# A change to a kernel

A Trainium2 kernel in raw Bass. Each change is traced through the code before it is run; then its result is given, and at the end why.

## The inputs

From the reference program:

~~~python
D_MODEL = 1024
BATCH = 1
SEQ = 512
DEPTH = 1
N_META = 16
ATT_HEADS = 8
ATT_KV_HEADS = 2
ATT_HEAD_DIM = 64
ATT_REP = ATT_HEADS // ATT_KV_HEADS
WINDOW = 128
BLOCK = 128
GLA_HEADS = 4
GLA_DK = 64
GLA_DV = 128
GLA_RANK = 16
GLA_TAU = 16.0
GLA_CHUNK = 64
N_DIR = 2
ATT_WIDTH = ATT_HEADS * ATT_HEAD_DIM
ATT_KV_WIDTH = ATT_KV_HEADS * ATT_HEAD_DIM
GLA_QK_WIDTH = GLA_HEADS * GLA_DK
GLA_WIDTH = GLA_HEADS * GLA_DV
MIX_WIDTH = ATT_WIDTH + GLA_WIDTH
PROJ_WIDTHS = (ATT_WIDTH, ATT_KV_WIDTH, ATT_KV_WIDTH, GLA_QK_WIDTH, GLA_QK_WIDTH, GLA_WIDTH, GLA_WIDTH, N_DIR * GLA_RANK)
IN_WIDTH = sum(PROJ_WIDTHS)
SPLIT_POINTS = tuple(int(v) for v in np.cumsum(PROJ_WIDTHS)[:-1])
D_FF = 2816
LN_EPS = 1e-5
DN_ALPHA = (2.0 * DEPTH) ** 0.25
DN_BETA = (8.0 * DEPTH) ** -0.25
kernel_name = "hymba_swa_gla_macaron_deepnorm_encoder"
_drawn_inputs = setup_inputs
def setup_inputs(seed: int = 0) -> dict:
    key = jax.random.key(seed)
    ks = jax.random.split(key, 24)
    nrm = jax.random.normal
    f32 = jnp.float32
    def gain(k, shape):
        return 1.0 + 0.02 * nrm(k, shape, f32)
    def small(k, shape, s=0.02):
        return s * nrm(k, shape, f32)
    return {
        'x': nrm(ks[0], (BATCH, SEQ, D_MODEL), f32),
        'meta_tokens': nrm(ks[1], (N_META, D_MODEL), f32),
        'ln_in_g': gain(ks[2], (D_MODEL,)),
        'ln_in_b': small(ks[3], (D_MODEL,)),
        'ffn1_ln_g': gain(ks[4], (DEPTH, D_MODEL)),
        'ffn1_ln_b': small(ks[5], (DEPTH, D_MODEL)),
        'ffn1_w_gate': nrm(ks[6], (DEPTH, D_MODEL, D_FF), f32) * D_MODEL ** -0.5,
        'ffn1_w_up': nrm(ks[7], (DEPTH, D_MODEL, D_FF), f32) * D_MODEL ** -0.5,
        'ffn1_w_down': nrm(ks[8], (DEPTH, D_FF, D_MODEL), f32) * (D_FF ** -0.5 * DN_BETA),
        'w_in': nrm(ks[9], (DEPTH, D_MODEL, IN_WIDTH), f32) * D_MODEL ** -0.5,
        'attn_sink': small(ks[10], (DEPTH, ATT_HEADS), 0.5),
        'gla_gate_w2': nrm(ks[11], (DEPTH, N_DIR, GLA_RANK, GLA_QK_WIDTH), f32) * GLA_RANK ** -0.5,
        'gla_gate_b': small(ks[12], (DEPTH, N_DIR, GLA_QK_WIDTH), 0.1),
        'gla_norm_g': gain(ks[13], (DEPTH, GLA_DV)),
        'w_out': nrm(ks[14], (DEPTH, MIX_WIDTH, D_MODEL), f32) * (MIX_WIDTH ** -0.5 * DN_BETA),
        'mix_ln_g': gain(ks[15], (DEPTH, D_MODEL)),
        'mix_ln_b': small(ks[16], (DEPTH, D_MODEL)),
        'ffn2_w_gate': nrm(ks[17], (DEPTH, D_MODEL, D_FF), f32) * D_MODEL ** -0.5,
        'ffn2_w_up': nrm(ks[18], (DEPTH, D_MODEL, D_FF), f32) * D_MODEL ** -0.5,
        'ffn2_w_down': nrm(ks[19], (DEPTH, D_FF, D_MODEL), f32) * (D_FF ** -0.5 * DN_BETA),
        'ffn2_ln_g': gain(ks[20], (DEPTH, D_MODEL)),
        'ffn2_ln_b': small(ks[21], (DEPTH, D_MODEL)),
    }
def setup_inputs(seed=0):
    import zlib
    import numpy as np
    out = dict(_drawn_inputs(seed))
    spreads = {}
    factors = {'attn_sink': 25.626,
     'gla_gate_b': 6.229,
     'gla_norm_g': 23.912,
     'mix_ln_g': 2.828,
     'mix_ln_b': 2.817,
     'ffn2_ln_g': 8.71,
     'ffn2_ln_b': 8.111}
    for name, (base, spread) in spreads.items():
        noise = np.random.default_rng([zlib.crc32(name.encode()), seed]).standard_normal(out[name].shape)
        drawn = base * np.exp(spread * noise) if base else spread * noise
        out[name] = __import__('jax').numpy.asarray(drawn.astype(out[name].dtype))
    for name, factor in factors.items():
        out[name] = (out[name] * factor).astype(out[name].dtype)
    return out
~~~

## The kernel

This version passes the check below. Parts that the changes do not touch are left out, as marked.

~~~python
from contextlib import ExitStack
import numpy as np
import concourse.bass as bass
from concourse import mybir
F32 = mybir.dt.float32
F16 = mybir.dt.float16
I32 = mybir.dt.int32
ALU = mybir.AluOpType
ACT = mybir.ActivationFunctionType
AX = mybir.AxisListType
LARGEST = bass.bass_isa.ReduceOp.max
P = 128
D_MODEL, SEQ, N_META = 1024, 512, 16
T = SEQ + N_META
HALF = T // 2
KD = D_MODEL // P
D_FF = 2816
KF = D_FF // P
HEADS, GROUPS, DH = 8, 2, 64
REP = HEADS // GROUPS
WINDOW = BLOCK = 128
NB = SEQ // BLOCK
G_HEADS, DK, DV, RANK, TAU = 4, 64, 128, 16, 16.0
N_DIR = 2
PAIRS = G_HEADS * DK // P
CH = 88
NCH = T // CH
MID = CH // 2
EPS = 1e-5
ALPHA = 2.0 ** 0.25
NEG = -1e30
EXP_LIMIT = 40.0 * TAU
SINK_COL = N_META
KEYS = T + 1
S_MID = N_META + 1 + 3 * BLOCK
S_END = N_META + 1 + 2 * BLOCK
S_META = N_META + 1 + BLOCK
MROW = 32
C_G = [0, 16, 32, 48]
C_B = [8, 24, 40, 56]
C_NORM = 64
C_GATE = 65
C_SINK = 69
C_SINKM = C_SINK + HEADS
N_PAR = C_SINKM + GROUPS
N_GU, N_DN = KF, KD
IN_COLS = [N_DIR * RANK + 2 * P] + [2 * P] * 8
N_IN, N_OUT = len(IN_COLS), KD // 2
GU = [0, N_GU + N_DN + N_IN + N_OUT]
DN = [GU[0] + N_GU, GU[1] + N_GU]
IN0 = DN[0] + N_DN
OUT0 = IN0 + N_IN
GU_COLS = 2 * KD * P
DN_COLS = KF * P
OUT_COLS = KD * 2 * P
SLOT = DN_COLS
N_CONST = 7
PRODUCTS = ((0, 0), (0, 1), (1, 0))
EXP_MASK = 0x7F800000
EXP_ONE = float(1 << 23)
EXP_TOP = 14
XF_GU, XF_IN, XF_INQ, XF_FOUND = [0, 2], 1, 3, 4
KF_A = KF - 2
HID, HID_B, MIX = [0, 3], [1, 4], 2
N_FOUND = 5
N_XF = XF_FOUND + N_FOUND
SHIFT_TILES = [4, 6, 4, 6]
SHIFT_SUMS = [sum(n - 1 for n in SHIFT_TILES[:L]) for L in range(5)]
HI_BESIDE = [0, 9, 18]
LO_BESIDE = [0, 8, 16]
B_STEPS = 9
def slopes():
    return [2.0 ** (-8.0 * (i + 1) / HEADS) for i in range(HEADS)]
def build(nc, xT, params, rel_mid, rel_first, bias_meta, ident_in, masks_in, reset_in, w2_in,
          gate, up, down, w_in, w_out, out):
    with ExitStack() as ctx:
        def sb(name, shape, dt=F32):
            return ctx.enter_context(nc.sbuf_tensor(name, shape, dt))
        def sem(name):
            return ctx.enter_context(nc.semaphore(name))
        PS = ctx.enter_context(nc.psum_tensor("PS", [P, 8, 512], F32))
        H = sb("H", [P, KD, T])
        X = sb("X", [P, KD, T])
        xs = sb("xs", [P, 2, KD, T], F16)
        stage = sb("stage", [P, 2, SLOT])
# ... lines 86 to 131 left out
        def part(pool, shape):
            buf, start, size = pools[pool]
            n = int(np.prod(shape[1:]))
            pools[pool][1] += n
            assert start + n <= size, (pool, start, n, size)
            ap = buf[0:shape[0], start:start + n]
            if len(shape) == 2:
                return ap
            names = "abcd"[:len(shape) - 1]
            return ap.rearrange(f"p ({' '.join(names)}) -> p {' '.join(names)}",
                                **{n: s for n, s in zip(names, shape[1:])})
# ... lines 143 to 152 left out
        V = part("X", [P, PAIRS, N_DIR, T])
# ... lines 154 to 169 left out
        PT = part("X", [P, GROUPS, 4, REP * BLOCK])
# ... lines 171 to 174 left out
        N_UNIT = 1 + NB * REP
# ... lines 176 to 178 left out
        def score_buf(n):
            return (scores, scores2)[n // 2 % 2].rearrange("p (a t) -> p a t", a=2)[:, n % 2, :]
# ... lines 181 to 225 left out
        res_ready_b = sem("res_ready_b")
# ... lines 227 to 275 left out
        def halves(ap):
            return ap.rearrange("p (h c) -> p h c", h=2)
        def pair(bank, rows=P):
            return PS[0:rows, bank:bank + 2, 0:HALF]
        def w_view(slot, part, kt, cols):
            return wsp[:, slot, part, 0:kt * cols].rearrange("p (k n) -> p k n", k=kt)
        Z = N_DIR * RANK
        TILES = ([("z", 0, 0, 0)] + [("g", i, i // 2, (Z if i < 2 else 0) + P * (i % 2)) for i in range(G_HEADS)]
# ... lines 284 to 286 left out
        LAST_OF = [max(n for n, t in enumerate(TILES) if t[2] == c) for c in range(N_IN)]
        GATES = [(j, d) for j in range(PAIRS) for d in range(N_DIR)]
        GATES_AFTER = {0: [0], 1: [1], 2: [2], 3: [3]}
        DECAYS_AT = {6: 0, 7: 1}
        UNITS = [(-1, 0)] + [(n, j) for n in range(NB) for j in range(REP)]
        def unit_keys(n):
            blocks = [0] if n < 0 else [b for b in (n - 1, n, n + 1) if 0 <= b < NB]
            lo, hi = SINK_COL + 1 + BLOCK * blocks[0], SINK_COL + 1 + BLOCK * (blocks[-1] + 1)
            runs = [(0, hi)] if blocks[0] == 0 else [(0, SINK_COL + 1), (lo, hi)]
            return runs, blocks
        def chunk(ap, c):
            return ap[..., CH * c:CH * (c + 1)]
        def unit_cols(u):
            return sum(hi - lo for lo, hi in unit_keys(UNITS[u][0])[0])
        def gate_col(q):
            j, d = GATES[q]
            return PAIRS * d + j
        x_sum, sq_sum = std, rstd
        delta, delta_sq = tmp_a[:, 0, :], tmp_a[:, 1, :]
        def add_tile(vector, engine, L, n):
            if n > 1:
                engine.wait_ge(x_summed, SHIFT_SUMS[L] + n - 1)
            vector.tensor_tensor(x_sum[:, :], X[:, 0, :] if n == 1 else x_sum[:, :], X[:, n, :], ALU.add).then_inc(x_summed, 1)
        block = ctx.enter_context(nc.Block())
        @block.sync
        def _(sp):
            def load_gu(f, m, slot):
                sp.dma_start(stage[:, slot, 0:KD * P], gate[f][m]).then_inc(w_loaded[slot], 16)
                sp.dma_start(stage[:, slot, KD * P:GU_COLS], up[f][m]).then_inc(w_loaded[slot], 16)
            def load_halves(src, slot, cols):
                h = cols // 2
                sp.dma_start(stage[:, slot, 0:h], src[:, 0:h]).then_inc(w_loaded[slot], 16)
                sp.dma_start(stage[:, slot, h:cols], src[:, h:cols]).then_inc(w_loaded[slot], 16)
# ... lines 320 to 322 left out
            for f in range(2):
                for m in range(2):
                    if f:
                        sp.wait_ge(w_ready, GU[f] + m - 1)
                    load_gu(f, m, (GU[f] + m) % 2)
                with sp.Fori(0, (N_GU - 2) // 2) as i:
                    for t in range(2):
                        sp.wait_ge(w_ready, GU[f] + 1 + t + 2 * i)
                        load_gu(f, 2 * i + 2 + t, (GU[f] + t) % 2)
                with sp.Fori(0, N_DN // 2) as i:
                    for t in range(2):
                        sp.wait_ge(w_ready, DN[f] - 1 + t + 2 * i)
                        load_halves(down[f][2 * i + t], (DN[f] + t) % 2, DN_COLS)
                if f == 0:
# ... lines 337 to 347 left out
        def _(pe):
            def shift_mean(L):
                pe.wait_ge(x_summed, SHIFT_SUMS[L + 1])
                for h in range(2):
                    mm = nc.tensor.matmul(PS[:, 6 + h, 0:HALF], ones[:, :], x_sum[:, h * HALF:(h + 1) * HALF], start=True, stop=True)
                mm.then_inc(mean_ready, 1)
# ... lines 354 to 371 left out
            def squares(L, src, first):
                if first:
                    pe.wait_ge(sq_summed, (KD - 2) * (L + 1))
                for h in range(2):
                    mm = nc.tensor.matmul(PS[:, 4 + h, 0:HALF], ones[:, :], src[:, h * HALF:(h + 1) * HALF],
                                          start=first, stop=not first)
                return mm
            def gu_tile(c, slot, m, s, f, first=False):
                pe.wait_ge(w_ready, c + 1)
                pe.wait_ge(hid_done, KF * f + m + 1)
                for g, k in [(g, k) for k in range(KD) for g in range(2)] if first else [(g, k) for g in range(2) for k in range(KD)]:
                    if first and g == 0:
                        pe.wait_ge(x_ready, 2 * KD * f + k + 1)
                    for wp, xp in PRODUCTS:
                        w = wsp[:, slot, wp, (g * KD + k) * P:(g * KD + k + 1) * P]
                        for h in range(2):
                            mm = nc.tensor.matmul(PS[:, 4 * s + 2 * g + h, 0:HALF], w, xs[:, xp, k, h * HALF:(h + 1) * HALF],
                                                  start=k == 0 and wp + xp == 0, stop=k == KD - 1 and wp == 1)
                mm.then_inc(gu_ready, 1)
            def res_tile(r, s, w, src, kt, k_sem=None, k0=0, norm=None, split_at=None, before_b=None):
                pe.wait_ge(res_done, r + 1)
                for k in range(kt):
# ... lines 394 to 402 left out
                    for wp, xp in PRODUCTS:
                        for h in range(2):
                            mm = nc.tensor.matmul(PS[:, 4 * b + 2 * s + h, 0:HALF], w(wp, k), src(xp, k)[:, h * HALF:(h + 1) * HALF],
                                                  start=k in (0, split_at) and wp + xp == 0,
                                                  stop=k + 1 in (kt, split_at) and wp == 1)
                mm.then_inc(res_ready if split_at is None else res_ready_b, 1)
            def ffn(f):
                for m in range(2):
# ... lines 411 to 414 left out
                def down_tile(c, slot, r, s, first=False, norm=None, before_b=None):
                    pe.wait_ge(w_ready, c + 1)
                    res_tile(r, s, lambda p, k: wsp[:, slot, p, k * P:(k + 1) * P], lambda p, k: hid_s[:, k, p, :], KF,
                             hs_ready if first else None, KF * f, norm, KF_A, before_b)
# ... lines 419 to 425 left out
                L = 2 * f + 1
# ... lines 427 to 449 left out
                def products(dst, cols, lhs_is_x, h=None):
                    for k in range(KD):
                        for wp, xp in PRODUCTS:
                            w = w_view(ci % 2, wp, KD, IN_COLS[c])[:, k, col:col + cols[0]]
                            x = xs[:, xp, k, cols[1]:cols[2]]
                            mm = nc.tensor.matmul(dst, x if lhs_is_x else w, w if lhs_is_x else x,
                                                  start=k == 0 and wp + xp == 0, stop=k == KD - 1 and wp == 1)
                    return mm
# ... lines 458 to 470 left out
            def gates(q):
                j, d = GATES[q]
                if q == 0:
                    pe.wait_ge(const_loaded, 16 * N_CONST)
                    pe.wait_ge(proj_done, 2 + 1)
                if q >= 2:
                    pe.wait_ge(gate_abs, q - 1)
                    pe.wait_ge(gate_min, q - 1)
                for h in range(2):
                    mm = nc.tensor.matmul(PS[:, 4 + 2 * (q % 2) + h, 0:HALF], w2[:, d, j * P:(j + 1) * P],
                                          zT[:, h * HALF:(h + 1) * HALF], start=True, stop=True)
                mm.then_inc(gate_ready, 1)
# ... lines 483 to 547 left out
            def gla_norm():
                for h in range(G_HEADS):
                    pe.wait_ge(o_sq, h + 1)
                    if h == 0:
                        pe.wait_ge(kx_done, PAIRS * NCH // 2)
                        pe.wait_ge(st_done, 2 * PAIRS * (NCH - 1))
                    if h >= 2:
                        pe.wait_ge(o_std, h - 1)
                    for x in range(2):
                        mm = nc.tensor.matmul(PS[:, 4 + 2 * (h % 2) + x, 0:HALF], ones_dv[:, :],
                                              tmp_a[:, h % 2, x * HALF:(x + 1) * HALF], start=True, stop=True)
                    mm.then_inc(o_ssum, 1)
# ... lines 560 to 594 left out
            def att_values(n):
# ... lines 596 to 602 left out
                for g in range(GROUPS):
                    dst = PS[DH * g:DH * (g + 1), 6 + (n + 1) % 2, 0:cols]
                    c = slice(DH * g, DH * (g + 1))
                    nc.tensor.matmul(dst, av[0:N_META, 0, c], PT[0:N_META, g, 0, 0:cols], start=True, stop=False)
                    for i, b in enumerate(blocks):
                        mm = nc.tensor.matmul(dst, av[:, 1 + b, c], PT[:, g, i + 1, 0:cols],
                                              start=False, stop=i == len(blocks) - 1)
# ... lines 610 to 628 left out
            for u in range(len(UNITS)):
                att_transposes(u)
                if u + 2 < len(UNITS):
                    att_scores(u + 2)
                if u == 0 or UNITS[u][1] == REP - 1:
                    att_values(UNITS[u][0])
            for n in range(KD):
# ... lines 636 to 643 left out
        def _(act):
# ... lines 645 to 652 left out
            def square(L, k):
                if L and k >= SHIFT_TILES[L]:
                    act.wait_ge(res_done, 2 + KD * (L - 1) + k + 1)
                else:
                    act.wait_ge(centred, KD * L + k + 1)
                if k >= 2:
                    act.wait_ge(sq_summed, (KD - 2) * L + max(1, k - 2))
                nc.scalar.activation(tmp_b[:, k % 2, :], X[:, k, :], ACT.Square).then_inc(squared, 1)
            def layer_norm(L):
# ... lines 662 to 670 left out
                for k in range(KD):
# ... lines 672 to 674 left out
                    if L < 3:
                        if L == 0 and k == 0:
                            act.wait_ge(b_step, B_STEPS)
                        nc.scalar.activation(xs[:, 0, k, :], X[:, k, :], ACT.Identity, scale=par_s[:, C_G[L] + k:C_G[L] + k + 1],
                                             bias=par_s[:, C_B[L] + k:C_B[L] + k + 1]).then_inc(x_hi, 1)
            def split_hi(c, slot, cols):
                act.wait_ge(w_scale, 4 * c + 3)
                nc.scalar.activation(wsp[:, slot, 0, 0:cols], stage[:, slot, 0:cols], ACT.Copy,
                                     scale=wscale[:, slot:slot + 1]).then_inc(w_hi, 1)
            def silu_tile(c, slot, m, s, f):
                act.wait_ge(gu_ready, KF * f + m + 1)
                act.wait_ge(out_scale, c + 1)
                nc.scalar.activation(halves(tmp_a[:, s, :]), pair(4 * s), ACT.Silu,
                                     scale=oscale[:, slot:slot + 1]).then_inc(silu_ready, 1)
            def ffn(f):
                with act.Fori(0, (N_GU - 2) // 2) as i:
                    for t in range(2):
                        c, slot = GU[f] + t + 2 * i, (GU[f] + t) % 2
                        split_hi(c + 1, 1 - slot, GU_COLS)
                        silu_tile(c, slot, 2 * i + t, t, f)
                def hidden_hi(first, last):
                    for m in range(first, last):
                        i = HID[f] if m < KF_A else HID_B[f]
                        if m in (0, KF_A):
                            act.wait_ge(h_step, 4 * i + 3)
                            act.wait_ge(hid_done, 2 + KF * f + (KF_A if m == 0 else KF))
                        if m >= 2:
                            act.wait_ge(hs_ready, KF * f + m - 1)
                        nc.scalar.activation(hid_s[:, m, 0, :], hid[:, m + 2, :], ACT.Copy,
                                             scale=hscale[:, i:i + 1]).then_inc(hs_hi, 1)
                for n, m in enumerate((KF_A, KF_A + 1)):
                    c = GU[f] + m
                    split_hi(c + 1, (c + 1) % 2, GU_COLS if m < KF - 1 else DN_COLS)
                    hidden_hi(HI_BESIDE[n], HI_BESIDE[n + 1])
                    silu_tile(c, c % 2, m, m % 2, f)
                hidden_hi(HI_BESIDE[2], KF)
                L = 2 * f + 1
                for q in range(N_DN):
                    c = DN[f] + q + 1
                    if q < N_DN - 1 or f == 0:
                        if q:
                            act.wait_ge(res_ready_b, KD * f + q)
                        split_hi(c, c % 2, DN_COLS if q < N_DN - 1 else KD * IN_COLS[0])
                    if q >= SHIFT_TILES[L]:
                        for k in range(0 if q == SHIFT_TILES[L] else q, q + 1):
                            square(L, k)
            def proj_out(n):
                kind, i, c, _ = TILES[n]
                bank = 2 * (n % 2)
                slot = (IN0 + c) % 2
                back = oscale[:, slot:slot + 1]
                def out(dst, src, func=ACT.Copy):
                    return nc.scalar.activation(dst, src, func, scale=back[0:src.shape[0]])
                act.wait_ge(proj_ready, n + 1)
                act.wait_ge(out_scale, IN0 + c + 1)
                if kind == "z":
                    last = out(halves(zT), pair(bank, Z))
# ... lines 732 to 745 left out
            def gates(q):
                act.wait_ge(gate_ready, q + 1)
                if q >= 2:
                    act.wait_ge(log_gate, q - 1)
                ln = tmp_a[:, q % 2, :]
                nc.scalar.activation(halves(ln), pair(4 + 2 * (q % 2)), ACT.Abs,
                                     bias=par[:, C_GATE + gate_col(q):C_GATE + gate_col(q) + 1]).then_inc(gate_abs, 1)
                act.wait_ge(gate_abs, q + 1)
                nc.scalar.activation(ln, ln, ACT.Exp, scale=-1.0).then_inc(gate_exp, 1)
                act.wait_ge(gate_exp, q + 1)
                nc.scalar.activation(ln, ln, ACT.Ln, bias=1.0).then_inc(gate_ln, 1)
# ... lines 757 to 772 left out
            def gla(j):
                for cc in range(NCH // 2):
                    n = j * (NCH // 2) + cc
                    act.wait_ge(kx_ready, n + 1)
                    nc.scalar.activation(kxT[:, 2 * cc:2 * cc + 2, :],
                                         PS[0:CH, 4 + n % 2, :].rearrange("p (s n) -> p s n", s=2), ACT.Copy).then_inc(kx_done, 1)
                for c in range(NCH):
                    n = j * NCH + c
                    act.wait_ge(o_ready, n + 1)
                    nc.scalar.activation(chunk(gO[:, 2 * j:2 * j + 2, :], c),
                                         PS[:, 4 + 2 * (n % 2):6 + 2 * (n % 2), 0:CH],
                                         ACT.Copy).then_inc(o_done, 1)
            def gla_norm():
                act.wait_ge(o_done, PAIRS * NCH)
                for h in range(G_HEADS):
                    if h >= 2:
                        act.wait_ge(o_ssum, h - 1)
                        act.wait_ge(o_rstd, h - 1)
                    nc.scalar.activation(tmp_a[:, h % 2, :], gO[:, h, :], ACT.Square).then_inc(o_sq, 1)
                    act.wait_ge(o_ssum, h + 1)
                    nc.scalar.activation(halves(tmp_b[:, h % 2, :]), pair(4 + 2 * (h % 2)), ACT.Sqrt,
                                         bias=eps[:, 0:1]).then_inc(o_std, 1)
            def att_exp(u):
                cols = unit_cols(u)
                for g in range(GROUPS):
                    i = 2 * u + g
                    act.wait_ge(s_max, i + 1)
                    p = score_buf(i)[:, 0:cols]
                    nc.scalar.activation(p, p, ACT.Exp, scale=-1.0, bias=smin[:, i:i + 1],
                                         accum_out=ssum[:, i:i + 1]).then_inc(p_exp, 1)
            def att_copy(u):
                n, j = UNITS[u]
                k = len(unit_keys(n)[1]) + 1
                act.wait_ge(pt_ready, 2 * u + 1)
                if n < 0:
                    act.wait_ge(o_final, G_HEADS)
                if n >= 0:
                    act.wait_ge(att_ready, n + 1)
                nc.scalar.activation(PT[:, 0, 0:k, j * P:(j + 1) * P],
                                     PS[:, 4, 0:k * P].rearrange("p (k n) -> p k n", n=P), ACT.Copy).then_inc(pt_act, 1)
            for k in range(KD):
                square(0, k)
                if k == 3:
                    split_hi(0, 0, GU_COLS)
            layer_norm(0)
            ffn(0)
            layer_norm(1)
            for n in range(len(TILES)):
                if n == 0 or n - 1 in LAST_OF:
                    c = IN0 + TILES[n][2] + 1
                    split_hi(c, c % 2, KD * 2 * P)
                    for q in GATES_AFTER.get(TILES[n][2] - 1, []):
                        gates(q)
# ... lines 826 to 841 left out
            for n in range(N_OUT):
                c = OUT0 + n + 1
                if n:
                    act.wait_ge(res_ready, KD + 2 * n)
                split_hi(c, c % 2, OUT_COLS if n < N_OUT - 1 else GU_COLS)
                if 2 * n >= SHIFT_TILES[2]:
                    for k in range(0 if 2 * n == SHIFT_TILES[2] else 2 * n, 2 * n + 2):
# ... lines 849 to 853 left out
        def _(dve):
            def centre(L):
                dve.wait_ge(mean_ready, L + 1)
                for k in range(KD):
                    x = halves((X if L == 0 or k < SHIFT_TILES[L] else H)[:, k, :])
                    nc.vector.scalar_tensor_tensor(x, pair(6), -float(KD) / SHIFT_TILES[L], x, ALU.mult, ALU.add).then_inc(centred, 1)
            def layer_norm(L):
# ... lines 861 to 867 left out
                def split_lo(k):
                    dve.wait_ge(x_hi, KD * L + k + 1)
                    nc.vector.scalar_tensor_tensor(xs[:, 1, k, :], H[:, k, :], xscale[:, L:L + 1], xs[:, 0, k, :],
                                                   ALU.mult, ALU.subtract).then_inc(x_ready, 1)
                for k in range(KD):
# ... lines 873 to 876 left out
                    nc.vector.tensor_tensor(X[:, k, :], X[:, k, :], rstd[:, :], ALU.mult).then_inc(normed, 1)
                    if k >= 2 and L < 3:
                        split_lo(k - 2)
                if L < 3:
                    split_lo(KD - 2)
                    split_lo(KD - 1)
            def scale_of(largest, e, neg, scale, inv, signal, at):
                nc.vector.tensor_scalar(e, largest.bitcast(I32), EXP_MASK, None, ALU.bitwise_and).then_inc(signal, 1)
                dve.wait_ge(signal, at + 1)
                nc.vector.tensor_scalar(neg, e, (EXP_TOP + 1) * EXP_ONE, -1.0, ALU.max, ALU.mult).then_inc(signal, 1)
                dve.wait_ge(signal, at + 2)
                nc.vector.tensor_scalar(scale.bitcast(I32), neg, (2 * 127 + EXP_TOP) * EXP_ONE, None, ALU.add).then_inc(signal, 1)
                nc.vector.tensor_scalar(inv.bitcast(I32), neg, -1.0, -EXP_TOP * EXP_ONE, ALU.mult, ALU.add).then_inc(signal, 1)
            def hidden_max(m):
                nc.vector.tensor_reduce(hmax[:, :].unsqueeze(2)[:, m, :], hid[:, m + 2, :], AX.X, ALU.max,
                                        apply_absolute_value=True).then_inc(h_max, 1)
            def chunk_max(c, slot, half_c, cols, tile=None, tile_at=0):
                one = slice(slot, slot + 1)
                if tile is not None:
                    dve.wait_ge(hid_done, 2 + tile_at + tile + 1)
                dve.wait_ge(w_loaded[slot], 32 * half_c + 32)
                nc.vector.tensor_reduce(cmax[:, one], stage[:, slot, 0:cols], AX.X, ALU.max,
                                        apply_absolute_value=True).then_inc(w_max, 1)
                if tile is not None:
                    hidden_max(tile)
            def split(c, slot, cols, xf=None, used=None):
                one = slice(slot, slot + 1)
                dve.wait_ge(w_all, c + 1)
                scale_of(call[:, one], cexp[:, one], cneg[:, one], wscale[:, one], winv[:, one], w_scale, 4 * c)
                if used is not None:
                    dve.wait_ge(proj_done, used)
                if xf is not None:
                    out_scale_of(c, slot, xf)
                dve.wait_ge(w_hi, c + 1)
                nc.vector.scalar_tensor_tensor(wsp[:, slot, 1, 0:cols], stage[:, slot, 0:cols], wscale[:, one],
                                               wsp[:, slot, 0, 0:cols], ALU.mult, ALU.subtract).then_inc(w_ready, 1)
            def out_scale_of(c, slot, xf):
                dve.wait_ge(w_scale, 4 * c + 4)
                nc.vector.tensor_tensor(oscale[:, slot:slot + 1], winv[:, slot:slot + 1], xinv[:, xf:xf + 1],
                                        ALU.mult).then_inc(out_scale, 1)
            def hidden_tile(m, slot, s, f):
                dve.wait_ge(silu_ready, KF * f + m + 1)
                nc.vector.scalar_tensor_tensor(halves(hid[:, m + 2, :]), pair(4 * s + 2), oscale[:, slot:slot + 1],
                                               halves(tmp_a[:, s, :]), ALU.mult, ALU.mult).then_inc(hid_done, 1)
            def residual_tile(n, s, r, slot, r_b=None):
                dve.wait_ge(res_ready, r + 1)
                sum_a = nc.vector.scalar_tensor_tensor(halves(X[:, n, :]), pair(2 * s), oscale[:, slot:slot + 1], halves(H[:, n, :]),
                                                       ALU.mult, ALU.add)
                if r_b is None:
                    sum_a.then_inc(res_done, 1)
                else:
                    sum_a.then_inc(res_a, 1)
                    dve.wait_ge(res_a, r_b + 1)
                    dve.wait_ge(res_ready_b, r_b + 1)
                    nc.vector.scalar_tensor_tensor(halves(X[:, n, :]), pair(4 + 2 * s), oscale_b[:, slot:slot + 1],
                                                   halves(X[:, n, :]), ALU.mult, ALU.add).then_inc(res_done, 1)
            def back_scale(i, share):
                one = slice(i, i + 1)
                dve.wait_ge(h_all, i + 1)
                scale_of(hall[:, one], hexp[:, one], hneg[:, one], hscale[:, one], hinv[:, one], h_step, 4 * i)
                dve.wait_ge(h_step, 4 * i + 4)
                nc.vector.tensor_scalar(xinv[:, XF_FOUND + i:XF_FOUND + i + 1], hinv[:, one], share, None, ALU.mult).then_inc(xf_done, 1)
            def ffn(f):
                def step(m):
                    c = GU[f] + m
                    last = m == KF - 1
                    cols = DN_COLS if last else GU_COLS
                    if m:
                        chunk_max(c + 1, (c + 1) % 2, (c + 1) // 2, cols, m - 1, KF * f)
                    split(c + 1, (c + 1) % 2, cols, None if last else XF_GU[f])
                    hidden_tile(m, c % 2, m % 2, f)
                def largest_hidden(i, first, last, reductions):
                    dve.wait_ge(h_max, (KF + 2) * f + last + reductions)
                    nc.vector.tensor_reduce(hm[:, i:i + 1], hmax[:, first:last], AX.X, ALU.max).then_inc(h_max, 1)
                def hidden_lo(first, last):
                    for m in range(first, last):
                        i = HID[f] if m < KF_A else HID_B[f]
                        dve.wait_ge(hs_hi, KF * f + m + 1)
                        nc.vector.scalar_tensor_tensor(hid_s[:, m, 1, :], hid[:, m + 2, :], hscale[:, i:i + 1], hid_s[:, m, 0, :],
                                                       ALU.mult, ALU.subtract).then_inc(hs_ready, 1)
                step(0)
                step(1)
                with dve.Fori(0, (N_GU - 4) // 2) as i:
                    for t in range(2):
                        m, c, slot = 2 + t + 2 * i, GU[f] + 2 + t + 2 * i, (GU[f] + t) % 2
                        chunk_max(c + 1, 1 - slot, (GU[f] + t + 3) // 2 + i, GU_COLS, m - 1, KF * f)
                        split(c + 1, 1 - slot, GU_COLS, XF_GU[f])
                        hidden_tile(m, slot, t, f)
                for n, m in enumerate((KF_A, KF_A + 1)):
                    c = GU[f] + m
                    cols = GU_COLS if n == 0 else DN_COLS
                    chunk_max(c + 1, (c + 1) % 2, (c + 1) // 2, cols, m - 1, KF * f)
                    if n == 0:
                        largest_hidden(HID[f], 0, KF_A, 0)
                    split(c + 1, (c + 1) % 2, cols, XF_GU[f] if n == 0 else None)
                    if n == 0:
                        back_scale(HID[f], 0.5 / ALPHA)
                    hidden_lo(LO_BESIDE[n], LO_BESIDE[n + 1])
                    hidden_tile(m, c % 2, m % 2, f)
                dve.wait_ge(hid_done, 2 + KF * (f + 1))
                hidden_max(KF - 1)
                largest_hidden(HID_B[f], KF_A, KF, 1)
                hidden_lo(LO_BESIDE[2], KF_A)
                back_scale(HID_B[f], 0.5 / ALPHA)
                hidden_lo(KF_A, KF)
                dve.wait_ge(xf_done, HID_B[f] + 1)
                for q in range(N_DN):
                    c = DN[f] + q
                    out_scale_of(c, c % 2, XF_FOUND + HID[f])
                    nc.vector.tensor_tensor(oscale_b[:, c % 2:c % 2 + 1], winv[:, c % 2:c % 2 + 1],
                                            xinv[:, XF_FOUND + HID_B[f]:XF_FOUND + HID_B[f] + 1],
                                            ALU.mult).then_inc(out_scale_b, 1)
                    if q < N_DN - 1 or f == 0:
                        cols, xf = (DN_COLS, None) if q < N_DN - 1 else (KD * IN_COLS[0], XF_IN)
                        chunk_max(c + 1, (c + 1) % 2, (c + 1) // 2, cols)
                        split(c + 1, (c + 1) % 2, cols, xf)
                    if q == SHIFT_TILES[2 * f + 1]:
                        centre(2 * f + 1)
                        dve.wait_ge(centred, KD * (2 * f + 2))
                    dve.wait_ge(out_scale, c + 1)
                    dve.wait_ge(out_scale_b, KD * f + q + 1)
                    residual_tile(q, q % 2, 2 * KD * f + q, c % 2, KD * f + q)
            def gates(q):
                j, d = GATES[q]
                v = V[:, j, d, :]
                lg = tmp_b[:, q % 2, :]
                dve.wait_ge(gate_abs, q + 1)
                nc.vector.tensor_scalar(halves(lg), pair(4 + 2 * (q % 2)), par[:, C_GATE + gate_col(q):C_GATE + gate_col(q) + 1],
# ... lines 1005 to 1030 left out
            def decayed(j, d):
                    q = N_DIR * j + d
                    dve.wait_ge(dec_exp, 4 * q + 1)
                    nc.vector.tensor_tensor(q_in[:, d, :], q_in[:, d, :], gqT[:, j, :], ALU.mult).then_inc(dec_dve, 1)
                    dve.wait_ge(dec_exp, 4 * q + 2)
                    nc.vector.tensor_tensor(k_in[:, d, :], k_in[:, d, :], gkT[:, j, :], ALU.mult).then_inc(dec_dve, 1)
# ... lines 1037 to 1068 left out
            def gla_norm():
                dve.wait_ge(o_done, PAIRS * NCH)
                for h in range(G_HEADS):
                    r = (std, rstd)[h % 2]
                    nc.vector.scalar_tensor_tensor(tmp_g[:, h % 2, :], gO[:, h, :], par[:, C_NORM:C_NORM + 1], sg[:, h, :],
                                                   ALU.mult, ALU.mult).then_inc(o_gated, 1)
                    dve.wait_ge(o_std, h + 1)
                    nc.vector.reciprocal(r[:, :], tmp_b[:, h % 2, :]).then_inc(o_rstd, 1)
                    dve.wait_ge(o_rstd, h + 1)
                    dve.wait_ge(o_gated, h + 1)
                    nc.vector.tensor_tensor(gO[:, h, :], tmp_g[:, h % 2, :], r[:, :], ALU.mult).then_inc(o_final, 1)
# ... lines 1080 to 1098 left out
            def att_recip(u):
                for g in range(GROUPS):
                    i = 2 * u + g
                    dve.wait_ge(p_exp, i + 1)
                    nc.vector.reciprocal(srec[:, i:i + 1], ssum[:, i:i + 1]).then_inc(p_rec, 1)
                if u >= 2:
                    dve.wait_ge(pt_ready, 2 * (u - 1))
                for g in range(GROUPS):
                    i = 2 * u + g
                    dve.wait_ge(p_rec, i + 1)
                    nc.vector.tensor_scalar(diag[:, u % 2, g, :], ident[:, :], srec[:, i:i + 1], None, ALU.mult).then_inc(diag_done, 1)
            def att_copy(u):
                n, j = UNITS[u]
                k = len(unit_keys(n)[1]) + 1
                dve.wait_ge(pt_ready, 2 * u + 2)
                if n >= 0:
                    dve.wait_ge(att_ready, n + 1)
                nc.vector.tensor_copy(PT[:, 1, 0:k, j * P:(j + 1) * P],
                                      PS[:, 5, 0:k * P].rearrange("p (k n) -> p k n", n=P)).then_inc(pt_dve, 1)
            def att_out(n):
                    dve.wait_ge(att_ready, n + 2)
                    o = PS[:, 6 + (n + 1) % 2, :]
                    if n < 0:
                        nc.vector.tensor_copy(mix[:, 0:REP, 0:N_META],
                                              o[:, 0:P].rearrange("p (r m) -> p r m", r=REP)[:, :, 0:N_META]).then_inc(att_done, 1)
                    else:
                        nc.vector.tensor_copy(mix[:, 0:REP, N_META + n * BLOCK:N_META + (n + 1) * BLOCK],
                                              o.rearrange("p (r m) -> p r m", r=REP)).then_inc(att_done, 1)
# ... lines 1127 to 1148 left out
            centre(0)
            chunk_max(0, 0, 0, GU_COLS)
            split(0, 0, GU_COLS, XF_GU[0])
            chunk_max(1, 1, 0, GU_COLS)
            layer_norm(0)
            ffn(0)
            chunk_max(IN0 + 1, (IN0 + 1) % 2, (IN0 + 1) // 2, KD * 2 * P)
            layer_norm(1)
            for i in range(N_IN):
                c = IN0 + i + 1
                if i:
                    chunk_max(c, c % 2, c // 2, KD * 2 * P)
                d = DECAYS_AT.get(i)
                if d is not None:
                    exponents(0, d)
                xf = None if i == N_IN - 1 else XF_INQ if i + 1 in (2, 6, 7) else XF_IN
                split(c, c % 2, KD * 2 * P, xf, 2 + LAST_OF[i - 1] + 1 if i else None)
                for q in GATES_AFTER.get(i - 1, []):
                    gates(q)
# ... lines 1168 to 1182 left out
            for u in range(len(UNITS)):
# ... lines 1184 to 1186 left out
                if u + 2 < len(UNITS):
                    att_max(u + 2)
                if u == 0 or UNITS[u][1] == REP - 1:
                    att_out(UNITS[u][0])
            dve.wait_ge(att_done, NB + 1)
# ... lines 1192 to 1194 left out
            nc.vector.tensor_reduce(hm[:, MIX:MIX + 1], mmax[:, :], AX.X, ALU.max).then_inc(m_max, 1)
            back_scale(MIX, 1.0 / ALPHA)
            for k in range(KD):
                dve.wait_ge(m_hi, k + 1)
# ... lines 1199 to 1201 left out
            for n in range(N_OUT):
                c = OUT0 + n
                out_scale_of(c, c % 2, XF_FOUND + MIX)
                last = n == N_OUT - 1
                cols = GU_COLS if last else OUT_COLS
                chunk_max(c + 1, (c + 1) % 2, (c + 1) // 2, cols)
                split(c + 1, (c + 1) % 2, cols, XF_GU[1] if last else None)
                if 2 * n == SHIFT_TILES[2]:
                    centre(2)
                    dve.wait_ge(centred, KD * 3)
                dve.wait_ge(out_scale, c + 1)
                for t in range(2):
                    residual_tile(2 * n + t, t, KD + 2 * n + t, c % 2)
            chunk_max(GU[1] + 1, (GU[1] + 1) % 2, (GU[1] + 1) // 2, GU_COLS)
            layer_norm(2)
            ffn(1)
            layer_norm(3)
        @block.gpsimd
        def _(pool):
            nc.gpsimd.memset(ones[:, :], 1.0 / D_MODEL).then_inc(ready0, 1)
            nc.gpsimd.memset(ones_dv[:, :], 1.0 / DV).then_inc(ready0, 1)
            nc.gpsimd.memset(eps[:, 0:1], EPS).then_inc(ready0, 1)
            nc.gpsimd.memset(eps[:, 1:2], EPS / ALPHA ** 2).then_inc(ready0, 1)
            nc.gpsimd.memset(kT[:, SINK_COL:SINK_COL + 1], 0.0).then_inc(ready0, 1)
            for n, s in enumerate((hid_done, hid_done, res_done, res_done, proj_done, proj_done)):
                nc.gpsimd.memset(credit[:, n:n + 1], 0.0).then_inc(s, 1)
            def over_all(c, slot):
                pool.wait_ge(w_max, c + 1)
                nc.gpsimd.partition_all_reduce(call[:, slot:slot + 1], cmax[:, slot:slot + 1], P, LARGEST).then_inc(w_all, 1)
            def add_squares(L, first, last):
                for n in range(first, last + 1):
                    pool.wait_ge(squared, KD * L + n + 1)
                    if n > 1:
                        pool.wait_ge(sq_summed, (KD - 2) * L + n - 1)
                    nc.gpsimd.tensor_tensor(sq_sum[:, :], tmp_b[:, 0, :] if n == 1 else sq_sum[:, :], tmp_b[:, n % 2, :],
                                            ALU.add).then_inc(sq_summed, 1)
            def add_tiles(L, first, last):
                for n in range(first, last + 1):
                    pool.wait_ge(res_done, 2 + KD * (L - 1) + n + 1)
                    add_tile(nc.gpsimd, pool, L, n)
            def shift_tiles(L):
                pool.wait_ge(delta_out, 2 * L + 1)
                for k in range(1, KD):
                    nc.gpsimd.tensor_tensor(X[:, k, :], X[:, k, :], delta, ALU.subtract).then_inc(shifted, 1)
            def hidden_chunks(f):
                for c in range(GU[f] + 2, DN[f] + 1):
                    over_all(c, c % 2)
                    if c == GU[f] + KF_A + 1:
                        pool.wait_ge(h_max, (KF + 2) * f + KF_A + 1)
                        over_all_h(HID[f])
                pool.wait_ge(h_max, (KF + 2) * (f + 1))
                over_all_h(HID_B[f])
            def down_chunks(f):
                L = 2 * f + 1
                for q in range(N_DN):
                    c = DN[f] + q + 1
                    if q < N_DN - 1 or f == 0:
                        over_all(c, c % 2)
                    if q == 1:
                        add_tiles(L, 1, 1)
                    elif 1 < q < SHIFT_TILES[L]:
                        add_tiles(L, q, q)
                    elif q >= SHIFT_TILES[L]:
                        if q < KD - 1:
                            add_squares(L, 1 if q == SHIFT_TILES[L] else q, q)
                if f == 0:
                    over_all(IN0 + 1, (IN0 + 1) % 2)
                shift_tiles(L)
            def over_all_h(i):
                nc.gpsimd.partition_all_reduce(hall[:, i:i + 1], hm[:, i:i + 1], P, LARGEST).then_inc(h_all, 1)
            pool.wait_ge(b_max, 1)
            nc.gpsimd.partition_all_reduce(ball[:, :], bmax[:, :], P, LARGEST).then_inc(b_all, 1)
# ... lines 1274 to 1282 left out
            def decays(j, dirs=range(N_DIR)):
                for d in dirs:
                    q = N_DIR * j + d
                    pool.wait_ge(dec_exp, 4 * q + 3)
                    nc.gpsimd.tensor_tensor(q_ex[:, d, :], q_ex[:, d, :], gqT[:, j, :], ALU.mult).then_inc(dec_pool, 1)
                    pool.wait_ge(dec_exp, 4 * q + 4)
                    nc.gpsimd.tensor_tensor(k_ex[:, d, :], k_ex[:, d, :], gkT[:, j, :], ALU.mult).then_inc(dec_pool, 1)
# ... lines 1290 to 1296 left out
            for src, dst in ((rel[:, S_MID:S_MID + S_END], bias_first), (rel[:, 0:S_MID], bias_mid)):
                for h, slope in enumerate(slopes()):
                    nc.gpsimd.tensor_scalar(dst[:, h, :], src, slope, None, ALU.mult).then_inc(rel_done, 1)
                pool.wait_ge(rel_done, HEADS if dst is bias_first else 2 * HEADS)
# ... lines 1301 to 1303 left out
            for n in range(N_OUT):
# ... lines 1305 to 1307 left out
                else:
                    add_squares(2, 1 if 2 * n == SHIFT_TILES[2] else 2 * n, min(2 * n + 1, KD - 2))
            over_all(GU[1] + 1, (GU[1] + 1) % 2)
            shift_tiles(2)
            hidden_chunks(1)
# ... lines 1313 to 1334 left out
def lay_out(x, meta_tokens, ln_in_g, ln_in_b, ffn1_ln_g, ffn1_ln_b, ffn1_w_gate, ffn1_w_up, ffn1_w_down,
            w_in, attn_sink, gla_gate_w2, gla_gate_b, gla_norm_g, w_out, mix_ln_g, mix_ln_b,
            ffn2_w_gate, ffn2_w_up, ffn2_w_down, ffn2_ln_g, ffn2_ln_b):
    def kcols(w):
        return w.reshape(-1, P, w.shape[1]).transpose(1, 0, 2)
    def chunks(w, cols):
        k = kcols(w)
        n = w.shape[1] // cols
        return k.reshape(P, -1, n, cols).transpose(2, 0, 1, 3).reshape(n, P, -1)
    tokens = np.concatenate([meta_tokens, x[0]], 0)
    arrays = {"xT": kcols(tokens.T).reshape(P, -1)}
    cols = [v.reshape(KD, P).T for v in (ln_in_g, ln_in_b, ffn1_ln_g, ffn1_ln_b, mix_ln_g, mix_ln_b, ffn2_ln_g, ffn2_ln_b)]
# ... lines 1347 to 1354 left out
    arrays["w2"] = w2
    for f, (g, u, dn) in enumerate([(ffn1_w_gate, ffn1_w_up, ffn1_w_down), (ffn2_w_gate, ffn2_w_up, ffn2_w_down)]):
        arrays[f"gate{f}"] = chunks(g[0], P)
        arrays[f"up{f}"] = chunks(u[0], P)
# ... lines 1359 to 1371 left out
def kernel(**inputs):
# ... lines 1373 to 1378 left out
    ap = {k: nc.dram_tensor(f"in_{k}", v.shape, F32, kind="ExternalInput").ap() for k, v in arrays.items()}
    out = nc.dram_tensor("out_T", (KD, P, SEQ), F32, kind="ExternalOutput").ap()
# ... lines 1381 to 1387 left out
~~~

## The check

Each version is built for the chip and then run in the instruction-level simulator with its race detector on. The run must end, and the outputs must be finite and agree with the reference within bounds. A version can fail by a data race, a semaphore race, a deadlock, NaN or inf, wrong values, a read of memory that it has not written, or a refusal by the build. The simulator fills memory that was never written with NaN and refuses most reads of bytes that still belong to an earlier tile.

## Change 1, to the kernel above

~~~diff
--- before.py
+++ after.py
@@ -66,8 +66,8 @@
 N_XF = XF_FOUND + N_FOUND
 SHIFT_TILES = [4, 6, 4, 6]
 SHIFT_SUMS = [sum(n - 1 for n in SHIFT_TILES[:L]) for L in range(5)]
-HI_BESIDE = [0, 9, 18]
-LO_BESIDE = [0, 8, 16]
+HI_STEPS = [0, 2, 7, KF_A]
+LO_STEPS = [0, 3, 5, 13]
 B_STEPS = 9
 def slopes():
     return [2.0 ** (-8.0 * (i + 1) / HEADS) for i in range(HEADS)]
@@ -702,18 +702,21 @@
                             act.wait_ge(hs_ready, KF * f + m - 1)
                         nc.scalar.activation(hid_s[:, m, 0, :], hid[:, m + 2, :], ACT.Copy,
                                              scale=hscale[:, i:i + 1]).then_inc(hs_hi, 1)
-                for n, m in enumerate((KF_A, KF_A + 1)):
-                    c = GU[f] + m
-                    split_hi(c + 1, (c + 1) % 2, GU_COLS if m < KF - 1 else DN_COLS)
-                    hidden_hi(HI_BESIDE[n], HI_BESIDE[n + 1])
-                    silu_tile(c, c % 2, m, m % 2, f)
-                hidden_hi(HI_BESIDE[2], KF)
+                c = GU[f] + KF_A
+                split_hi(c + 1, (c + 1) % 2, GU_COLS)
+                hidden_hi(HI_STEPS[0], HI_STEPS[1])
+                silu_tile(c, c % 2, KF_A, 0, f)
+                split_hi(c + 2, c % 2, DN_COLS)
+                hidden_hi(HI_STEPS[1], HI_STEPS[2])
+                silu_tile(c + 1, (c + 1) % 2, KF_A + 1, 1, f)
+                hidden_hi(HI_STEPS[2], HI_STEPS[3])
+                split_hi(c + 3, (c + 1) % 2, DN_COLS)
+                hidden_hi(KF_A, KF)
                 L = 2 * f + 1
                 for q in range(N_DN):
                     c = DN[f] + q + 1
-                    if q < N_DN - 1 or f == 0:
-                        if q:
-                            act.wait_ge(res_ready_b, KD * f + q)
+                    if 0 < q < N_DN - 1 or q and f == 0:
+                        act.wait_ge(res_ready_b, KD * f + q)
                         split_hi(c, c % 2, DN_COLS if q < N_DN - 1 else KD * IN_COLS[0])
                     if q >= SHIFT_TILES[L]:
                         for k in range(0 if q == SHIFT_TILES[L] else q, q + 1):
@@ -900,6 +903,9 @@
                 if tile is not None:
                     hidden_max(tile)
             def split(c, slot, cols, xf=None, used=None):
+                chunk_scale(c, slot, xf, used)
+                chunk_lo(c, slot, cols)
+            def chunk_scale(c, slot, xf=None, used=None):
                 one = slice(slot, slot + 1)
                 dve.wait_ge(w_all, c + 1)
                 scale_of(call[:, one], cexp[:, one], cneg[:, one], wscale[:, one], winv[:, one], w_scale, 4 * c)
@@ -907,6 +913,8 @@
                     dve.wait_ge(proj_done, used)
                 if xf is not None:
                     out_scale_of(c, slot, xf)
+            def chunk_lo(c, slot, cols):
+                one = slice(slot, slot + 1)
                 dve.wait_ge(w_hi, c + 1)
                 nc.vector.scalar_tensor_tensor(wsp[:, slot, 1, 0:cols], stage[:, slot, 0:cols], wscale[:, one],
                                                wsp[:, slot, 0, 0:cols], ALU.mult, ALU.subtract).then_inc(w_ready, 1)
@@ -962,23 +970,30 @@
                         chunk_max(c + 1, 1 - slot, (GU[f] + t + 3) // 2 + i, GU_COLS, m - 1, KF * f)
                         split(c + 1, 1 - slot, GU_COLS, XF_GU[f])
                         hidden_tile(m, slot, t, f)
-                for n, m in enumerate((KF_A, KF_A + 1)):
-                    c = GU[f] + m
-                    cols = GU_COLS if n == 0 else DN_COLS
-                    chunk_max(c + 1, (c + 1) % 2, (c + 1) // 2, cols, m - 1, KF * f)
-                    if n == 0:
-                        largest_hidden(HID[f], 0, KF_A, 0)
-                    split(c + 1, (c + 1) % 2, cols, XF_GU[f] if n == 0 else None)
-                    if n == 0:
-                        back_scale(HID[f], 0.5 / ALPHA)
-                    hidden_lo(LO_BESIDE[n], LO_BESIDE[n + 1])
-                    hidden_tile(m, c % 2, m % 2, f)
+                c, f0 = GU[f] + KF_A, KF * f
+                slot, other = c % 2, (c + 1) % 2
+                chunk_max(c + 1, other, (c + 1) // 2, GU_COLS, KF_A - 1, f0)
+                largest_hidden(HID[f], 0, KF_A, 0)
+                chunk_scale(c + 1, other, XF_GU[f])
+                back_scale(HID[f], 0.5 / ALPHA)
+                chunk_lo(c + 1, other, GU_COLS)
+                chunk_max(c + 2, slot, (c + 2) // 2, DN_COLS)
+                hidden_tile(KF_A, slot, 0, f)
+                chunk_scale(c + 2, slot)
+                hidden_lo(LO_STEPS[0], LO_STEPS[1])
+                chunk_lo(c + 2, slot, DN_COLS)
+                hidden_lo(LO_STEPS[1], LO_STEPS[2])
+                chunk_max(c + 3, other, (c + 3) // 2, DN_COLS, KF_A, f0)
+                hidden_tile(KF_A + 1, other, 1, f)
+                chunk_scale(c + 3, other)
+                hidden_lo(LO_STEPS[2], LO_STEPS[3])
                 dve.wait_ge(hid_done, 2 + KF * (f + 1))
                 hidden_max(KF - 1)
                 largest_hidden(HID_B[f], KF_A, KF, 1)
-                hidden_lo(LO_BESIDE[2], KF_A)
+                hidden_lo(LO_STEPS[3], KF_A)
                 back_scale(HID_B[f], 0.5 / ALPHA)
                 hidden_lo(KF_A, KF)
+                chunk_lo(c + 3, other, DN_COLS)
                 dve.wait_ge(xf_done, HID_B[f] + 1)
                 for q in range(N_DN):
                     c = DN[f] + q
@@ -986,7 +1001,7 @@
                     nc.vector.tensor_tensor(oscale_b[:, c % 2:c % 2 + 1], winv[:, c % 2:c % 2 + 1],
                                             xinv[:, XF_FOUND + HID_B[f]:XF_FOUND + HID_B[f] + 1],
                                             ALU.mult).then_inc(out_scale_b, 1)
-                    if q < N_DN - 1 or f == 0:
+                    if 0 < q < N_DN - 1 or q and f == 0:
                         cols, xf = (DN_COLS, None) if q < N_DN - 1 else (KD * IN_COLS[0], XF_IN)
                         chunk_max(c + 1, (c + 1) % 2, (c + 1) // 2, cols)
                         split(c + 1, (c + 1) % 2, cols, xf)
@@ -1244,7 +1259,7 @@
                 for k in range(1, KD):
                     nc.gpsimd.tensor_tensor(X[:, k, :], X[:, k, :], delta, ALU.subtract).then_inc(shifted, 1)
             def hidden_chunks(f):
-                for c in range(GU[f] + 2, DN[f] + 1):
+                for c in range(GU[f] + 2, DN[f] + 2):
                     over_all(c, c % 2)
                     if c == GU[f] + KF_A + 1:
                         pool.wait_ge(h_max, (KF + 2) * f + KF_A + 1)
@@ -1255,7 +1270,7 @@
                 L = 2 * f + 1
                 for q in range(N_DN):
                     c = DN[f] + q + 1
-                    if q < N_DN - 1 or f == 0:
+                    if 0 < q < N_DN - 1 or q and f == 0:
                         over_all(c, c % 2)
                     if q == 1:
                         add_tiles(L, 1, 1)
~~~

### Trace

1. The hunks in order.
 - Constants: `HI_STEPS = [0, 2, 7, 20]` and `LO_STEPS = [0, 3, 5, 13]` replace the BESIDE lists.
 - ACT `ffn`: the last two gate/up tiles are unrolled, and `split_hi(c + 3)` moves ahead of `hidden_hi(KF_A, KF)`. The down loop skips q=0. This touches `wsp`, `hid_s`, `w_hi`, `hs_hi`.
 - DVE `split`: becomes `chunk_scale` plus `chunk_lo`.
 - DVE `ffn` tail: reordered around `cmax`, `wscale`, `winv`, `oscale`, `hmax`, `hid_s`. The down loop skips q=0.
 - Pool: `hidden_chunks` takes one more chunk, and `down_chunks` skips q=0.

2. Numbers. KF=22, KF_A=20, GU=[0, 43], DN=[22, 65]. For f=0, c=20, slot=0, other=1. For f=1, c=63, slot=1, other=0. Tile parity is 0 for m=20 and 1 for m=21, as the literals say. HI ranges are 0-2, 2-7, 7-20, 20-22; LO ranges are 0-3, 3-5, 5-13, 13-20, 20-22. Both cover 0..21 once, in order.

3. Does every chunk still get exactly one maximum, reduction, scale and split? In f=0, DVE does 21, 22, 23 in the tail, then q=1..7 give 24..30. Pool: `range(2, 24)` ends at 23, then q=1..7 give 24..30. ACT: 21, 22, 23, then 24..30. In f=1 the tail gives 64, 65, 66 and q=1..6 give 67..72, the last down chunk. The condition parses as `(0 < q < 7) or (q and f == 0)`, so q=0 is excluded everywhere. The counts of `w_max`, `w_all`, `w_scale`, `w_hi` and `w_ready` stay aligned with the chunk numbers.

4. Load counts. Chunk 22 waits `w_loaded[0]` >= 32*11+32 = 384, which is twelve even chunks 0..22. Chunk 23 waits 384 on slot 1, twelve odd chunks. For f=1, chunk 65 waits 32*32+32 = 1056 (33 odd chunks), and chunk 66 waits 32*33+32 = 1088 (34 even chunks). SP issues chunk 22 at `w_ready` 21 and chunk 23 at 22; both are reached by `chunk_lo(21)` at the latest, before either maximum is taken. Each stage slot is therefore free when loaded.

5. `h_max`. `hidden_max(19)` brings 20, and `largest_hidden(HID, 0, 20, 0)` waits 20 and makes 21. Pool waits 21 after `over_all(21)`, so `chunk_scale(21)`, needing `w_all` 22, is not behind that wait. `hidden_max(20)` now rides on `chunk_max(23)`: it waits `hid_done` 2+20+1 = 23, met by `hidden_tile(20)` just issued, and makes 22. `hidden_max(21)` makes 23, and the second `largest_hidden` waits 22+1 = 23 and makes 24. For f=1, 24 is added to each. Pool reaches its 24 wait only after `over_all(23)`, which needs `w_max` 24, already issued earlier on DVE. No cycle.

6. Can ACT and DVE block each other in the first part? ACT: `split_hi(21)` needs `w_scale` 87, given by `chunk_scale(21)`. Hi 0 and 1 need `h_step` 3 and `hid_done` 22; both are given before `chunk_lo(21)`. DVE then takes `chunk_max(22)` and `hidden_tile(20)`, needing `silu_ready` 21. ACT reaches that silu after only hi 0 and 1, which have no `hs_ready` wait. PE tile 20 needs `w_ready` 21 and `hid_done` 21, both met.

7. Middle part. DVE `chunk_scale(22)` raises `w_scale` to 92; ACT `split_hi(22)` waits 91. DVE lo 0,1,2 wait `hs_hi` 1,2,3; ACT hi 2 waits `hs_ready` 1, made by lo 0. `chunk_lo(22)` waits `w_hi` 23, already ahead of hi 2 on ACT. Lo 3 and 4 need hi 3 and 4, which need `hs_ready` 2 and 3. ACT hi 6 needs `hs_ready` 5, made by lo 4, the last of `hidden_lo(3, 5)`. So ACT gets past hi 6 to `silu_tile(21)`, and `hidden_tile(21)` is served. The margin here is exact, and it closes.

8. Last part. Lo 5..12 need hi 5..12, with hi m needing `hs_ready` m-1; hi 12 needs lo 10. Lo 13..19 pair with hi 13..19 likewise. ACT `split_hi(23)` waits `w_scale` 95, raised by `chunk_scale(23)` before lo 5. Hi 20 waits `h_step` 4*1+3, `hid_done` 24 and `hs_ready` 19, all given before `hidden_lo(20, 22)`. `chunk_lo(23)` waits `w_hi` 24, issued before hi 20. No deadlock.

9. Is `wsp` overwritten while TensorE still reads it? `split_hi(22)` follows `silu_tile(20)`, which waited `gu_ready` 21, so tile 20 is complete. `split_hi(23)` follows `silu_tile(21)`, which waited `gu_ready` 22, freeing slot 1. The removed q=0 split had no `res_ready_b` wait, so none was lost. At q=1, `split_hi(24)` waits `res_ready_b` 1, the end of the tile using slot 0. DVE lo writes sit behind `w_hi`.

10. Scale registers. `chunk_scale(23)` overwrites `wscale[1]` and `winv[1]`. ACT's read for chunk 21 is behind the `w_hi` 22 wait, and `out_scale_of(21)` has already used `winv[1]`. Does it damage `oscale[1]`, needed by tile 21? With `xf=None` it writes no `oscale`. At q=0 `out_scale_of(22)` reads `winv[0]`; chunk 24's scale replaces it only at q=1. At q=1 `out_scale_of(23)` reads `winv[1]` behind `w_scale` 96. The `out_scale` count remains 22 after gate/up, then 23 at q=0. Without `xf`, `chunk_lo` has no direct wait for `wscale`. The Trainium skill's Vector page warns that the DRAIN does not protect a same-engine read after write, but `w_hi` implies that ACT saw `w_scale` 4c+3, the increment of that very write. Closed.

11. `cmax` and `call`. `chunk_max(22)` rewrites `cmax[0]`; Pool's read for chunk 20 is behind `w_all` 21, waited earlier. `chunk_max(23)` rewrites `cmax[1]` after `w_all` 22. `call[1]` is rewritten by Pool after `w_max` 24, and DVE's scale chain for chunk 21 had completed its first step through `w_scale` waits.

12. `hid_s` against `hid`. The line placing `hid_s` is left out; the m+2 shift and `hs_ready` m-1 suggest that `hid_s[m]` lies over tile m-2. Hi 2..6 would replace tiles 0..4, whose maxima landed before `back_scale`. Hi 20 replaces tile 18 after lo 18. `hidden_tile` 20 and 21 write `hid` slots 22 and 23, beyond any `hid_s` tile.

13. PSUM. Could the first down tile hit banks 0-1 while tile 20 is being evacuated? Down waits `w_ready` 23, and `chunk_lo(22)` is after `hidden_tile(20)`, which waited for the silu. The b group (k>=20) needs `hs_ready` 21, after `hidden_tile(21)` read banks 6-7 and its silu read 4-5. Parts of `res_tile` and PE `ffn` are left out, but their printed waits keep their meaning. Operands are of kinds already used on these engines.

14. Weighing. Counts, rings and bank orders all close. The riskiest new access is ACT's early `split_hi(c + 3, ...)` into slot `other` of `wsp`; `act.wait_ge(gu_ready, KF * f + m + 1)` in the preceding `silu_tile` closes it. The tightest wait is hi 6 on lo 4, closed by `hidden_lo(3, 5)` preceding `hidden_tile(21)`. The forecast is a pass.

Verdict before the run: it passes the check (chance of passing: 93 in 100).

### Result

The version passed the check.

## Why change 1 passed

A near version deadlocked:

~~~text
DeadlockException: Deadlock detected!
simulate(): machine quiescent with 28 timeline(s) still parked — deadlock:
  core 0 I-5074: parked on SemWait { wait: SyncWait { sync_type: semaphore, id: 139, ant_name: Some("hs_ready"), wait_mode: sem_ge_imm, wait_value: Some(1), wait_reg: None }, receive_overhead_ns: 8 }
  core 0 I-6017: parked on SemWait { wait: SyncWait { sync_type: semaphore, id: 123, ant_name: Some("silu_ready"), wait_mode: sem_ge_imm, wait_value: Some(21), wait_reg: None }, receive_overhead_ns: 7 }
[cut]
~~~

From that version to this one:

~~~diff
--- before.py
+++ after.py
@@ -67,5 +67,5 @@
 SHIFT_TILES = [4, 6, 4, 6]
 SHIFT_SUMS = [sum(n - 1 for n in SHIFT_TILES[:L]) for L in range(5)]
-HI_STEPS = [0, 3, 9, KF_A]
+HI_STEPS = [0, 2, 7, KF_A]
 LO_STEPS = [0, 3, 5, 13]
 B_STEPS = 9
~~~

The place most easily broken is the cross-wait between ACT's `hidden_hi` and DVE's `hidden_lo`, which are interleaved with the last two gate/up tiles: some hi come before the first silu, but no lo comes before DVE's `hidden_tile` 20. For m >= 2, hi m waits `hs_ready` m-1 (f=0), which lo m-2 makes.

DVE issues `hidden_tile(KF_A, slot, 0, f)` before any lo, and that tile waits `silu_ready` 21. ACT must therefore reach `silu_tile(c, c % 2, KF_A, 0, f)` without needing a lo. `HI_STEPS = [0, 2, 7, KF_A]` puts only hi 0 and 1 there, neither with an `hs_ready` wait. Before the second silu the last hi is 6; it needs `hs_ready` 5 from lo 4, the last that `hidden_lo(LO_STEPS[1], LO_STEPS[2])` issues ahead of `hidden_tile(KF_A + 1, other, 1, f)`.

The near version's 3 put hi 2 before the first silu. Its message shows the pair: one instruction parked on `hs_ready` 1, which is hi 2, and one on `silu_ready` 21, which is DVE's tile 20. Each queue stands in front of the instruction the other needs.

Its 9 would likely have deadlocked too: hi 8 needs `hs_ready` 7 from lo 6, behind `hidden_tile(21)` (not run separately). The rule comes from the code's waits and the engines' in-order queues, and the message confirms it.

On a chip. No chip run of this version is shown, and a pass in the simulator leaves that open.

The trace in hindsight. The forecast was right. Steps 6 and 7 decided it: step 6 found that the first silu follows "only hi 0 and 1, which have no `hs_ready` wait", and step 7 matched hi 6 to lo 4. The recount agrees: `w_scale` 87, 91, 92 and 95, `w_loaded` 384, 1056 and 1088, `h_max` 21 and 24, and `hs_ready` 5 and 11 all hold. Step 14 names the hi 6 margin but not the equally exact one at hi 2, where the near version stopped. Step 12 guesses the left-out placement of `hid_s`, and step 13 leans on partly printed `res_tile` and PE `ffn`. The pass settles both in the simulator only.

To carry over. When two in-order engines exchange work in batches around shared tiles, check each batch's last item: the item it waits for must be issued by the other engine before that engine waits for anything this one issues after the batch.
